# A change to a kernel

A Trainium2 kernel in raw Bass. Each change is traced through the code before it is run; then its result is given, and at the end why.

## The inputs

From the reference program:

~~~python
D_MODEL = 1024
BATCH = 1
SEQ = 256
DEPTH = 1
HEAD_DIM = 64
SB_HEADS = 8
MB_HEADS = 8
SB_WIDTH = SB_HEADS * HEAD_DIM
MB_WIDTH = MB_HEADS * HEAD_DIM
SB_QBLOCK = 128
MB_BLOCK = 256
MB_TOPK = 3
MB_QCHUNK = 64
REL_BUCKETS = 32
REL_MAX_DIST = 128
IN_WIDTH = 3 * SB_WIDTH + 3 * MB_WIDTH + 2 * D_MODEL
N_EXPERTS = 64
N_GROUPS = 8
TOPK_GROUPS = 4
TOPK_EXPERTS = 8
EXPERT_FF = 256
SHARED_FF = 256
ROUTED_SCALE = 2.5
MOE_ROW_BLOCK = 256
N_MOD = 6
EPS = 1e-6
NEG = -1e30
D_CONV = D_MODEL
CONV_WIDTH = 3
MLA_HEADS = 8
QK_NOPE = 128
QK_ROPE = 64
V_HEAD = 128
Q_LORA = 256
KV_LORA = 128
ROPE_THETA = 10000.0
Q_BLOCK = 128
MEM_LEN = 256
MEM_HEADS = 4
MEM_HEAD_DIM = D_MODEL // MEM_HEADS
N_EXPERTS_2 = 16
EXPERT_FF_2 = 1024
CAPACITY_FACTOR = 2
IN_COLS = 3 * D_CONV + Q_LORA + KV_LORA + QK_ROPE + 2 * D_MODEL
_drawn_inputs = setup_inputs
def setup_inputs(seed=0):
    out = dict(first_inputs(seed))
    for name, value in second_inputs(seed + 1).items():
        if name != "x":
            out[name + "_2"] = value
    return out
def setup_inputs(seed=0):
    import zlib
    import numpy as np
    out = dict(_drawn_inputs(seed))
    spreads = {}
    factors = {'norm_mix_g_2': 2.917,
     'conv_b_2': 4.249,
     'q_norm_g_2': 8.0,
     'kv_norm_g_2': 8.0,
     'b_gate_2': 8.0,
     'norm_mem_g_2': 8.0,
     'norm_memkv_g_2': 8.0,
     'norm_moe_g_2': 10.209,
     'norm_final_g_2': 8.031}
    for name, (base, spread) in spreads.items():
        noise = np.random.default_rng([zlib.crc32(name.encode()), seed]).standard_normal(out[name].shape)
        drawn = base * np.exp(spread * noise) if base else spread * noise
        out[name] = __import__('jax').numpy.asarray(drawn.astype(out[name].dtype))
    for name, factor in factors.items():
        out[name] = (out[name] * factor).astype(out[name].dtype)
    return out
~~~

## The kernel

This version passes the check below. Parts that the changes do not touch are left out, as marked.

~~~python
import math
from contextlib import ExitStack
import numpy as np
import concourse.bass as bass
from concourse import mybir
F32 = mybir.dt.float32
F32R = mybir.dt.float32r
I32 = mybir.dt.int32
ALU = mybir.AluOpType
ACT = mybir.ActivationFunctionType
AX = mybir.AxisListType.X
P = 128
D = 1024
KT = D // P
T = 256
# ... lines 16 to 18 left out
HEADS = 8
PAIRS = HEADS // 2
HD = 64
E1, FF1 = 64, 256
# ... lines 23 to 30 left out
STEADY = 18 + 12 * ROUNDS1
PIECES = 8
PIECE_AT = {_p: _u for _u, _p in enumerate((10, 11, 13, 14, 16, 17, 19, 20))}
UP_SH_AT, DOWN_SH_AT = 8, 22
FIRST_SLOT = [3 * _p for _p in range(6)] + [18 + 12 * _i + _m for _i in range(ROUNDS1) for _m in (0, 3, 6)]
GATES = [2] * 6 + [2, 2, 4] * ROUNDS1
REUSED = {FIRST_SLOT[_p] + GATES[_p] + 6: _u // 2 + 1 for _p, _u in PIECE_AT.items() if _u % 2}
# ... lines 38 to 43 left out
MEMH = 4
RING, SLOT = 6, 4096
# ... lines 46 to 51 stand in the diff
    VEC[_name] = (sum(n for _, n in VEC.values()), _rows)
VEC2 = {}
# ... lines 54 to 61 stand in the diff
def shape_tables():
    r = np.arange(P)
    cst = np.zeros((P, C_WIDTH), np.float32)
    cst[:, C_ID:C_ID + P] = np.eye(P)
# ... lines 66 to 72 stand in the diff
    cst[:, C_PIDX] = r
    cst[r, C_SUM1 + r % E1] = 1.0
    cst[r[r % 32 < E2], C_SUM2 + r[r % 32 < E2] % 32] = 1.0
    half = MLA_ROPE // 2
    inv = (1.0 / (10000.0 ** (np.arange(0, MLA_ROPE, 2, dtype=np.float32) / np.float32(MLA_ROPE)))).astype(np.float32)
    ang = np.arange(T, dtype=np.float32)[None, :] * inv[:, None]
    rope = np.zeros((P, R_WIDTH), np.float32)
# ... lines 80 to 98 left out
    order = np.zeros((P, S_WIDTH), np.float32)
# ... lines 100 to 105 left out
    onehot = (np.arange(32)[:, None] == bucket[None, :]).astype(np.float32)
    return {"cst": cst, "rope": rope, "buckets": onehot, "order": order}
ADA_FIRST, ADA = 4, 12
ADA_BEHIND = {2: (4,), 3: (5, 6), 4: (7, 8), 5: (9,)}
ADA_ORDER = (0, 2, 1, 3) + tuple(range(ADA_FIRST, ADA))
IN_A = {}
CHUNKS_A = [("w_ada", 512 * ADA_ORDER[_j], 512, 8) for _j in range(ADA_FIRST)]
for _c in range(10):
    IN_A[_c] = len(CHUNKS_A)
# ... lines 115 to 118 left out
CHUNKS_B = [("w_in_2", 3072, 512, 8), ("w_in_2", 0, 512, 8), ("w_in_2", 512, 512, 8), ("w_uq_2", 0, 1536, 2), ("w_ukv_2", 0, 2048, 1)]
# ... lines 120 to 129 left out
SLOT_A, NA = slots_of(CHUNKS_A, 0)
SLOT_B, NAB = slots_of(CHUNKS_B, NA)
NB = NAB - NA
NU = NA - 1
# ... lines 134 to 175 left out
def build(nc, a, out):
    ctx = ExitStack()
    with ctx:
        def sb(name, shape, dt=F32):
            return ctx.enter_context(nc.sbuf_tensor(name, shape, dt))
        def sem(name):
            return ctx.enter_context(nc.semaphore(name))
# ... lines 183 to 185 left out
        ring = nc.alloc_sbuf_tensor_at("ring", [P, RING, SLOT], F32, offset=ring_place)
        ring_r = nc.alloc_sbuf_tensor_at("ring_r", [P, RING, SLOT], F32R, offset=ring_place)
        NBUF, BUF = 13, KT * T
        sb("arena_place", [P, NBUF * BUF])
        place = nc.sbuf_base - NBUF * BUF * 4
# ... lines 191 to 204 stand in the diff
            return arena_r[:, i * BUF + off:i * BUF + off + n]
        def tiles(i, n=KT):
            return buf(i, n * T).rearrange("p (k t) -> p k t", t=T)
        ident = cst[:, C_ID:C_ID + P]
# ... lines 209 to 215 stand in the diff
        V1 = buf(4).rearrange("p (t f) -> p t f", t=TT)
        G1 = tiles(5, 16)
        merged = tiles(8)
# ... lines 219 to 225 stand in the diff
        ada_rows = [buf(6, 512, 1024), buf(6, 512, 1536)]
        late_rows = [buf(9, 512, 0), buf(9, 512, 512)]
# ... lines 228 to 233 stand in the diff
        mx1 = small[:, 0:4].rearrange("p (i t) -> p i t", i=2)
# ... lines 235 to 248 left out
        wr1 = buf(10, KT * E1).rearrange("p (k e) -> p k e", k=KT)
# ... lines 250 to 254 left out
        Pg1 = buf_r(5, TT * XW, 0).rearrange("p (t c) -> p t c", t=TT)
# ... lines 256 to 268 stand in the diff
        y_s = buf(4, D, 0)
# ... lines 270 to 279 left out
        rope = buf(10, R_WIDTH)
# ... lines 281 to 288 left out
        wr2 = wr2_flat[:, 0:KT * E2].rearrange("p (k e) -> p k e", k=KT)
        gu2_s = rt[:, 1184:1696]
        yn = tiles(4)
# ... lines 292 to 300 left out
        PARTS = {"h1": (tiles_r(0), tiles_r(1)), "O": (tiles_r(2), tiles_r(7)),
                 "merged": (tiles_r(9), tiles_r(8)), "h4": (tiles_r(2), tiles_r(1)), "conv": (tiles_r(2), tiles_r(5)),
                 "mla": (tiles_r(1), tiles_r(6)), "yn": (tiles_r(2), tiles_r(4)), "h5": (tiles_r(3), tiles_r(1)),
                 "mo": (tiles_r(3), tiles_r(2))}
# ... lines 305 to 314 stand in the diff
        mem_normed, mem_moved = sem("memory_normed"), sem("memory_moved")
        kv_in, kv_made, kv_copied = sem("memory_weights_arrived"), sem("memory_piece_made"), sem("memory_piece_copied")
# ... lines 317 to 327 stand in the diff
        bank_free = [sem(f"bank{i}_free") for i in range(BANKS + 1)]
# ... lines 329 to 332 left out
        bias_staged = sem("bias_staged")
        sb_abs, sb_soft, sb_rest, sb_arg, sb_exp, sb_a = (
            sem(n) for n in ("sb_abs_ready", "sb_softplus_ready", "sb_log_rest_ready", "sb_log_a_ready", "sb_exp_ready", "sb_a_ready"))
        at_max, at_exp, at_p_ready = sem("softmax_max_ready"), sem("softmax_exp_ready"), sem("softmax_p_ready")
# ... lines 337 to 340 left out
        x_high, x_low = sem("activation_high_ready"), sem("activation_low_ready")
        again_in = sem("x_arrived_again")
# ... lines 343 to 348 left out
        up_sh_in, up_made, up_copied = (sem(n) for n in ("shared_up_loaded", "shared_up_made", "shared_up_used"))
        y20_done = sem("first_rows_done_moe2")
        y0_done, pT_done, pT_copied, scattered = (sem(n) for n in ("y0_done", "onehot_transposed", "onehot_copied", "scattered"))
        acc_read = sem("accumulators_read")
        down_sh_in = sem("shared_down_arrived")
# ... lines 354 to 364 left out
        block = ctx.enter_context(nc.Block())
        def bank(name):
            return psum[:, AT[name][0], :]
        def full(eng, name):
            eng.wait_ge(bank_full[AT[name][0]], AT[name][1] + 1)
            return bank(name)
        def evacuated(eng, name):
            eng.wait_ge(bank_free[AT[name][0]], AT[name][1] + 1)
        def frees(ins, name):
            ins.then_inc(bank_free[AT[name][0]], 1)
        def where(chunk_id):
            part, n = chunk_id
            chunks, at, base, loads = (CHUNKS_A, SLOT_A, 0, load_a) if part == "a" else (CHUNKS_B, SLOT_B, NA, load_b)
            s = at[n] % RING
            return s, loads[s], 16 * sum(pieces(chunks[m]) for m in range(n + 1) if at[m] % RING == s)
        def pieces(spec):
            return 2 if spec[:3] == ("w_in_2", 3072, 512) else 1
        added = [buf(11, SLOT), buf(9, SLOT)]
        ORDER2 = (0, 1, "first added", "second added", 2, 3, 4, 5)
# ... lines 384 to 396 stand in the diff
                return added[1], load_x[1], 0
            s = (NA + NB + j) % RING
            return ring[:, s, :], load_b[s], sum(pieces(CHUNKS_B[m]) for m in range(len(CHUNKS_B)) if SLOT_B[m] % RING == s)
        def gate_and_up(c, first):
            if first and c == PARTED:
# ... lines 402 to 409 left out
        def _(sp):
            def load(ap, spec, done):
                name, c0, cols, k = spec
                if spec[:3] == ("w_in_2", 3072, 512):
                    dst = ap.rearrange("p (k c) -> p k c", k=k)
                    src = a[name][0].rearrange("(k p) c -> p k c", p=P)
                    sp.dma_start(dst[:, :, 0:448], src[:, :, 3072:3520]).then_inc(done, 16)
                    sp.dma_start(dst[:, :, 448:512], src[:, :, 3456:3520]).then_inc(done, 16)
                elif name == "shared_gate":
                    dst = ap[:, 0:KT * FF1].rearrange("p (k f) -> p k f", k=KT)
                    sp.dma_start(dst, a["w_gate_sh"][0].rearrange("(k p) f -> p k f", p=P)).then_inc(done, 16)
                elif spec == CHUNKS_A[IN_A[0]]:
                    dst = ap.rearrange("p (k c) -> p k c", k=k)
                    for h, landed in enumerate((first_in, done)):
                        sp.dma_start(dst[:, 4 * h:4 * h + 4, :], a[name][0, 512 * h:512 * h + 512, 0:cols].rearrange("(k p) c -> p k c", p=P))\
                          .then_inc(landed, 16)
# ... lines 426 to 439 stand in the diff
                for h in range(2) if c else halves:
# ... lines 441 to 451 stand in the diff
                    full(sp, "shg")
                else:
                    sp.wait_ge(used_a, i + ((NA if m < RING else NU) + m - RING + 1))
            def gate_or_up(m, w, e0, e1, i=0):
                reuse(m)
                c = m % RING
# ... lines 458 to 474 left out
            def quad(m, e, i=0):
                for g, w in enumerate(("w_gate_e", "w_up_e")):
# ... lines 477 to 479 left out
                down(m + 5, e[2], e[3], i)
# ... lines 481 to 495 stand in the diff
                pair(21 + i * 12, es[2:4])
                quad(24 + i * 12, es[4:8])
            extra = sp.value_load(tab_i[0:1, PLANNED + EXTRA:PLANNED + EXTRA + 1], min_val=0, max_val=EXTRA // 4)
# ... lines 499 to 511 stand in the diff
                    dst = gate_and_up(c, first)
                    for g, w in enumerate(("w_exp_gate_2", "w_exp_up_2")):
                        src = a[w][0, i * 4 + (c // 4 + 4 * (not first))].rearrange("(p k) f -> p (k f)", p=P)
                        sp.dma_start(dst[g], src[:, (c % 4) * 2 * FF2:((c % 4) + 1) * 2 * FF2]).then_inc(landed, 16)
                else:
                    f0 = (c - 16) // 2 * 2 * P
                    rows = lambda j: a["w_exp_down_2"][0, i * 4 + (j + 4 * (not first)), f0:f0 + 2 * P, :]
                    if c < LAST_ROWS:
                        dst = place.rearrange("p (e k) -> p e k", e=2)
                        for j in range(2):
                            sp.dma_start(dst[:, j], rows(2 * (c % 2) + j).rearrange("(p k) f -> p (k f)", k=2)).then_inc(landed, 16)
                    else:
# ... lines 524 to 540 stand in the diff
                    sp.wait_ge(used_b, i * 24 + (NB + 24 + c - RING2 + 1))
                    expert2(c, i, False)
# ... lines 543 to 547 left out
        def arrived(eng, chunk_id):
            _, done, value = where(chunk_id)
            eng.wait_ge(done, value)
        def arrived_moe1(eng, m, i=None):
# ... lines 552 to 554 left out
            eng.wait_ge(load_a[s], count if i is None else i * (16 * DMAS[m]) + count)
        def arrived_moe2(eng, i, c, n=0):
            _, landed, base = slot2(c, not n)
            parts = [2] * LAST_ROWS + [4] * (24 - LAST_ROWS)
            same = lambda first, last: sum(parts[m] for m in range(last) if slot2(m, first)[1] is landed)
            if n:
# ... lines 561 to 587 stand in the diff
            def copy_out(name, dst, src=None):
                src = full(act, name) if src is None else src
                frees(A(dst, src, ACT.Copy), name)
            turns_a = [None]
            def high(k, quarters=range(4)):
                if k >= len(SPLIT):
                    return
                for q in quarters:
                    if k == 0 and q == 0:
                        act.wait_ge(first_in, 16)
                    if q == (2 if k == 0 else 0):
# ... lines 599 to 601 left out
                        if part == "a":
                            if m >= RING:
                                act.wait_ge(used_a, m - RING + 1)
                        elif m - NA < RING:
                            act.wait_ge(used_a, turns_a[0] * 6 + (STEADY + m - RING + 1 + NU - NA))
                        else:
                            act.wait_ge(used_b, m - NA - RING + 1)
                    whole, _, hi = split_views(k, q)
                    A(hi, whole, ACT.Copy).then_inc(w_high, 1)
            def x_high_part(name, half):
# ... lines 612 to 617 stand in the diff
            act.wait_ge(x_in, 16)
            for j in range(4):
# ... lines 620 to 626 stand in the diff
                act.wait_ge(act_step, count)
# ... lines 628 to 642 left out
            for c in range(6):
                high(1 + c)
                for j in range(2):
                    nm = f"in{c}_{j}"
                    if c in (0, 1, 3, 4):
                        m = 4 * (c - (c > 2)) + 2 * j
                        if m < 12:
                            act.wait_ge(bias_out, 16)
# ... lines 651 to 658 left out
            for p in range(PAIRS + 1):
# ... lines 660 to 669 left out
                if p < PAIRS:
                    act.wait_ge(sb_abs, 3 * p + 2)
# ... lines 672 to 677 stand in the diff
                          accum_out=sm1[:, i, 1:2]).then_inc(at_exp, 1)
                    nm = f"in{6 + p}_0"
                    copy_out(nm, G1[:, 4 * p:4 * p + 2, :], full(act, nm).rearrange("p (k t) -> p k t", t=T))
                if p == PAIRS:
# ... lines 682 to 685 left out
                if p < PAIRS:
                    high(7 + p, (0, 1))
                    if p:
                        full(act, f"av{p - 1}")
# ... lines 690 to 692 left out
                    nm = f"in{6 + p}_1"
# ... lines 694 to 699 stand in the diff
                act.wait_ge(merged_ready, 2 * half + 2)
# ... lines 701 to 725 left out
            def moe1_pass(p, m, gu, j, i3=0, i12=0, late=0):
                d = 2 if gu == 4 else 1
                act.wait_ge(used_a, i12 + (NU + m + gu))
# ... lines 729 to 733 left out
                if not late and p + i3 == UP_SH_AT:
                    act.wait_ge(up_made, 1)
                    act.wait_ge(mem_normed, 1)
                    A(memM, memN, ACT.Copy).then_inc(mem_moved, 1)
                u = None if late else PIECE_AT.get(p + i3)
                if u is not None:
                    act.wait_ge(kv_made, u + 1)
# ... lines 741 to 748 left out
                act.wait_ge(used_a, i12 + (NU + m + gu + d))
# ... lines 750 to 764 left out
            def squares_of_x(j, done, dst=sq[1]):
                A(dst[:, 2 * j:2 * j + 2, :], xT[:, 2 * j:2 * j + 2, :], ACT.Square).then_inc(done, 1)
            def high_pair(name, j):
                A(PARTS[name][0][:, 2 * j:2 * j + 2, :], hT[:, 2 * j:2 * j + 2, :], ACT.Copy).then_inc(x_high, 1)
            for j in range(4):
                act.wait_ge(acc_read, j + 1)
# ... lines 771 to 776 stand in the diff
                if j % 2 == 0:
                    high(kb + 1, (j, j + 1))
                squares_of_x(j, act_squares)
                for k in (2 * j, 2 * j + 1):
                    ins = A(sq_g[:, k, :], xT[:, k, :], ACT.Square, scale=vcol("final_g", k))
# ... lines 782 to 802 left out
            def latent_exp(s):
                act.wait_ge(at_max, HEADS + s + 1)
# ... lines 805 to 839 left out
            x_high_part("yn", 0)
            high(kb + 15)
            act.wait_ge(merged_ready, 8)
            x_high_part("yn", 1)
            high(kb + 16)
# ... lines 845 to 850 stand in the diff
                act.wait_ge(row_mean, n + 1)
# ... lines 852 to 858 left out
            def memory_exp(s):
                act.wait_ge(at_max, 2 * HEADS + s + 1)
# ... lines 861 to 885 left out
            act.wait_ge(at_max, 2 * HEADS + MEMH + 1)
# ... lines 887 to 895 left out
            act.sem_inc(y20_copied, 1)
            with act.Fori(0, TURNS2) as i:
                for e in range(4):
                    act.wait_ge(used_b, i * 24 + (NB + 4 * e + 4))
# ... lines 900 to 907 left out
            for j in range(4):
                act.wait_ge(acc_read, 5 + j)
                A(sq[1][:, 2 * j:2 * j + 2, :], xT[:, 2 * j:2 * j + 2, :], ACT.Square).then_inc(act_squares, 1)
# ... lines 911 to 919 left out
        def _(dve):
# ... lines 921 to 935 left out
            def x_low_part(name, half):
                hi, lo = PARTS[name]
                for q in (4 * half, 4 * half + 2):
                    k = slice(q, q + 2)
                    dve.wait_ge(x_high, 4 * PART_AT[name] + q // 2 + 1)
                    V.tensor_tensor(lo[:, k, :], WHOLE_X[name][:, k, :], hi[:, k, :].bitcast(F32), ALU.subtract).then_inc(x_low, 1)
            dve.wait_ge(vec_in, 16)
            dve.wait_ge(cst_in, 16)
            V.memset(bias_st[:, T:PAD], NEG).then_inc(bias_staged, 1)
# ... lines 945 to 954 left out
            def mean(n):
# ... lines 956 to 959 left out
                dve.sem_inc(mean_ready, 1)
# ... lines 961 to 970 left out
            def mean_of_parts(name, rstd):
# ... lines 972 to 974 left out
                dve.sem_inc(mean_ready, 1)
# ... lines 976 to 978 left out
            dve.wait_ge(x_in, 16)
# ... lines 980 to 996 left out
            for c in range(6):
# ... lines 998 to 1003 left out
                if c == 2:
                    dve.wait_ge(mem_in, 16)
# ... lines 1006 to 1014 left out
            for p in range(PAIRS + 1):
                h = 2 * p
                if p < PAIRS:
                    full(dve, f"zz{p}")
                    z = psum[:, 0:2, 0:W3]
                    dve.wait_ge(sb_abs, 3 * p + 1)
                    step(V.tensor_scalar(sc_lb, z, HD ** -0.5, 0.0, ALU.mult, ALU.min))
# ... lines 1022 to 1028 stand in the diff
                    frees(V.scalar_tensor_tensor(sc_p[:, :, P:W3], s[:, :, P:W3], HD ** -0.5, biasT[:, h:h + 2, :], ALU.mult, ALU.add),
                          f"ss{p}")
# ... lines 1031 to 1036 left out
                if p < PAIRS:
# ... lines 1038 to 1044 left out
                    dve.wait_ge(at_exp, 2 * p + 2)
# ... lines 1046 to 1052 left out
                if p:
                    ps = full(dve, f"av{p - 1}").rearrange("p (b t) -> p b t", b=2)
                    dve.wait_ge(x_high, 4 * PART_AT["O"] + p)
                    frees(V.tensor_tensor(o_lo[:, p - 1::4, :], ps, o_hi32[:, p - 1::4, :], ALU.subtract), f"av{p - 1}")
                if p < PAIRS:
# ... lines 1058 to 1063 left out
                    dve.sem_inc(sb_arg, 1)
# ... lines 1065 to 1067 left out
            dve.sem_inc(x_low, 4)
# ... lines 1069 to 1088 left out
            dve.wait_ge(again_in, 16)
# ... lines 1090 to 1125 left out
            dve.sem_inc(route_ready, 1)
            dve.wait_ge(act_func, 9)
            step(V.tensor_scalar(lg, lg, 1.0, None, ALU.add))
# ... lines 1129 to 1135 stand in the diff
            for g in range(TT * GROUPS):
# ... lines 1137 to 1184 left out
            dve.sem_inc(route_ready, 1)
# ... lines 1186 to 1228 left out
            dve.wait_ge(order_in, 16)
# ... lines 1230 to 1252 left out
            dve.sem_inc(route_ready, 1)
# ... lines 1254 to 1266 left out
            dve.sem_inc(route_ready, 1)
# ... lines 1268 to 1358 left out
            def add_accumulated(j, gate):
                if gate is None:
                    dve.wait_ge(scattered2, 4 * TURNS2 + j + 1)
                else:
                    dve.wait_ge(scattered, j + 1)
# ... lines 1364 to 1374 left out
            def low_pair(name, j):
                hi, lo = PARTS[name]
                k = slice(2 * j, 2 * j + 2)
                dve.wait_ge(x_high, 4 * PART_AT[name] + j + 1)
                V.tensor_tensor(lo[:, k, :], WHOLE_X[name][:, k, :], hi[:, k, :].bitcast(F32), ALU.subtract).then_inc(x_low, 1)
            def low_gained(j):
                hi, lo = PARTS["h4"]
                dve.wait_ge(x_high, 4 * PART_AT["h4"] + j + 1)
# ... lines 1383 to 1385 left out
                ins.then_inc(x_low, 1)
# ... lines 1387 to 1427 left out
            dve.sem_inc(q_scaled, 1)
# ... lines 1429 to 1436 left out
            dve.wait_ge(rope_in, 16)
# ... lines 1438 to 1520 left out
            for j in range(4):
# ... lines 1522 to 1526 left out
                V.tensor_tensor(yn[:, 2 * j:2 * j + 2, :], yn[:, 2 * j:2 * j + 2, :], g, ALU.add).then_inc(merged_ready, 1)
# ... lines 1528 to 1548 left out
            def row_mean_of(name, n):
# ... lines 1550 to 1552 left out
                dve.sem_inc(row_mean, 1)
# ... lines 1554 to 1567 left out
            for h in range(MEMH):
                ps = full(dve, f"mO{h}").rearrange("p (k t) -> p k t", t=T)
                dve.wait_ge(x_high, 4 * PART_AT["mo"] + h + 1)
# ... lines 1571 to 1573 left out
            dve.sem_inc(x_low, 4)
# ... lines 1575 to 1606 left out
            dve.sem_inc(route_ready, 1)
# ... lines 1608 to 1614 left out
            for ahead in (g2_copied, aT2_ready, y21_copied):
                dve.sem_inc(ahead, 1)
            with dve.Fori(0, TURNS2) as i:
# ... lines 1618 to 1642 left out
                dve.wait_ge(used_b, i * 24 + (NB + 24))
# ... lines 1644 to 1654 left out
            dve.sem_inc(row_mean, 1)
# ... lines 1656 to 1662 left out
        def _(pe):
# ... lines 1664 to 1674 left out
            def product(ps_of, w, x, arriving=None, gives=None):
# ... lines 1676 to 1678 left out
                for k in range(nk):
                    if (k0 + k) % 2 == 0:
                        pe.wait_ge(x_low, 4 * PART_AT[name] + (k0 + k) // 2 + 1)
# ... lines 1682 to 1728 left out
            def chunk(part, n, whole=True):
                name, _, cols, k = (CHUNKS_A if part == "a" else CHUNKS_B)[n]
# ... lines 1731 to 1737 left out
                return v(ring_r[:, (s + 1) % RING, :]), v(ring_r[:, s, :])
            chunk_a = lambda n, cols=None: chunk("a", n)
            chunk_b = lambda n, cols=None: chunk("b", n)
            def used(sem_, slots=2):
# ... lines 1742 to 1748 stand in the diff
            def columns(n, place=None, rows=None, gives=None):
                evacuated(pe, f"ada{n}")
# ... lines 1751 to 1757 left out
            def modulation(n, place, gives=None):
# ... lines 1759 to 1769 left out
                if ADA_FIRST < n < ADA - 2:
                    columns(n - 1, gives=(used_a, 1)).then_inc(mod_full, 1)
# ... lines 1772 to 1792 left out
            def project_by_halves(w):
                hi, lo = PARTS["h1"]
                for half in range(2):
                    for j in range(2):
                        name = f"in0_{j}"
                        ps = bank(name) if half else start(name)
                        for t in range(2):
                            c = slice((2 * j + t) * P, (2 * j + t + 1) * P)
                            for k in range(4 * half, 4 * half + 4):
                                if j == 0 and t == 0 and k % 2 == 0:
                                    pe.wait_ge(x_low, 4 * PART_AT["h1"] + k // 2 + 1)
# ... lines 1804 to 1852 left out
            for p in range(PAIRS):
                start(f"zz{p}")
                q, k = [QK[r, p, :] for r in halves], [QK[r, 4 + p, :] for r in halves]
                for i in range(2):
                    ins = mm(psum[:, i, 0:T], k[i][:, 0:P], q[i], start=True, stop=True)
                    if p and i == 0:
                        ins.then_inc(used_a, 2)
# ... lines 1860 to 1937 left out
            pe.wait_ge(wr1_in, 16)
# ... lines 1939 to 2035 left out
            def memory_piece(u):
# ... lines 2037 to 2049 left out
                ins.then_inc(kv_made, 1)
            def shared_down():
                pe.wait_ge(down_sh_in, 16)
# ... lines 2053 to 2055 left out
            def moe1_pass(p, m, j, kind, prev, i3=0, turn_i=None, copied=None, nxt=None, turned_next=None, late=0):
# ... lines 2057 to 2071 left out
                for g in range(2):
# ... lines 2073 to 2084 left out
                    ins.then_inc(used_a, gu // 2)
# ... lines 2086 to 2120 left out
                if not late and p + i3 == UP_SH_AT:
                    pe.wait_ge(up_sh_in, 16)
# ... lines 2123 to 2130 left out
                for half in range(2):
# ... lines 2132 to 2138 left out
                    if half:
                        ins.then_inc(used_a, d)
# ... lines 2141 to 2184 left out
            for j in range(4):
                scatter1(2, 2 * j, 2 * j + 2).then_inc(scattered, 1)
# ... lines 2187 to 2190 left out
            for q in range(4):
                pe.wait_ge(x_low, 4 * PART_AT["h4"] + q + 1)
# ... lines 2193 to 2243 left out
            for j in range(4):
                ps = start(f"kn{j}")
                for t in range(2):
                    c0 = (2 * j + t) * HK
                    ins = mm(ps[:, t * T:(t + 1) * T], w[:, 0, c0:c0 + MLA_NOPE], low[:, 2, :], start=True, stop=True)
                    if j == 0 and t == 0:
                        ins.then_inc(used_b, 1)
# ... lines 2251 to 2256 left out
            pe.wait_ge(rope_in, 16)
            perm = rope[:, R_PERM:R_PERM + P]
            for j in range(3):
# ... lines 2260 to 2262 left out
                for n, m in enumerate((4 + 2 * j, 5 + 2 * j) if j < 2 else (3,)):
                    ins = mm(ps[:, n * T:(n + 1) * T], perm, low[:, m, :], start=True, stop=True)
                    if j == 0 and n == 0:
                        ins.then_inc(used_b, 1)
# ... lines 2267 to 2287 left out
            def latent_turn(h, gives=None):
                pe.wait_ge(at_p_ready, HEADS + h + 1)
# ... lines 2290 to 2348 left out
            def memory_turn(h, gives=None):
                pe.wait_ge(at_p_ready, 2 * HEADS + h + 1)
# ... lines 2351 to 2385 left out
            for t in range(TT):
                if t:
                    ins.then_inc(used_b, 2)
# ... lines 2389 to 2418 left out
            pe.wait_ge(wr2_in, 16)
# ... lines 2420 to 2473 left out
            pe.sem_inc(pwT2_done, 1)
            pe.sem_inc(scattered2, 4)
            def moe2_turn(i, n):
# ... lines 2477 to 2481 left out
                for e in range(4):
# ... lines 2483 to 2487 left out
                    for c in range(4 * e, 4 * e + 4):
# ... lines 2489 to 2499 left out
                        ins.then_inc(used_b, 1)
# ... lines 2501 to 2518 left out
                for c in range(16, LAST_ROWS, 2):
# ... lines 2520 to 2523 left out
                    down_products(c - 15, lambda e: pair[e // 2][:, e % 2, 1]).then_inc(used_b, 2)
                for c in range(LAST_ROWS, 24):
                    arrived_moe2(pe, i, c, n)
                    w = slot2(c, not n)[0].rearrange("p (e f) -> p e f", e=4)
                    down_products(c - 16, lambda e: w[:, e]).then_inc(used_b, 1)
# ... lines 2529 to 2556 left out
                    done(ins, "row7")
# ... lines 2558 to 2565 stand in the diff
                vectors[0:32, off + r0:off + r0 + n] = rows.T
            else:
                vectors[:, off + r0:off + r0 + n] = rows.reshape(n, P).T
    columns = lambda v: v[0].T.reshape(KT, P, T).transpose(1, 0, 2).reshape(P, KT * T)
    return {**rest, "vectors": vectors, "x_columns": columns(rest.pop("x")), "mem_columns": columns(rest.pop("mem_2"))}
_OUTS = [((1, T, D), "float32")]
def kernel(**inputs):
    import numpy as _np
# ... lines 2574 to 2580 stand in the diff
        arrays[f"in_{name}_dram"] = x
        aps[name] = nc.dram_tensor(f"in_{name}_dram", x.shape, _mybir.dt.from_np(x.dtype), kind="ExternalInput").ap()
    out = nc.dram_tensor("out_0_dram", _OUTS[0][0], _mybir.dt.from_np(_np.dtype(_OUTS[0][1])), kind="ExternalOutput").ap()
# ... lines 2584 to 2586 left out
~~~

## The check

Each version is built for the chip and then run in the instruction-level simulator with its race detector on. The run must end, and the outputs must be finite and agree with the reference within bounds. A version can fail by a data race, a semaphore race, a deadlock, NaN or inf, wrong values, a read of memory that it has not written, or a refusal by the build. The simulator fills memory that was never written with NaN and refuses most reads of bytes that still belong to an earlier tile.

## Change 1, to the kernel above

~~~diff
--- before.py
+++ after.py
@@ -46,6 +46,7 @@
 RING2 = 8
 BANKS = 7
 PAD = 383
+ROWS_BIAS = 16
 VEC = {}
 for _name, _rows in (("c", 8), ("b_ada", 48), ("norm1_g", 8), ("norm2_g", 8), ("final_g", 8), ("norm_mix_g_2", 8),
                      ("norm_mem_g_2", 8), ("norm_memkv_g_2", 8), ("norm_moe_g_2", 8), ("norm_final_g_2", 8)):
@@ -54,8 +55,10 @@
 for _name, _rows in (("b_gate_2", 16), ("conv_w_2", 24), ("conv_b_2", 8), ("q_norm_g_2", 2), ("kv_norm_g_2", 1),
                      ("rel_bias", 8)):
     VEC2[_name] = (sum(n for _, n in VEC2.values()), _rows)
-C_ID, C_BEFORE, C_ONES, C_BEFORE2, C_AFTER, C_IOTA, C_SEL, C_PIDX, C_SUM1, C_SUM2 = 0, 128, 256, 384, 512, 640, 768, 769, 770, 834
-C_WIDTH = 850
+VEC2_AT = sum(n for _, n in VEC.values())
+VEC_WIDTH = VEC2_AT + sum(n for _, n in VEC2.values())
+C_ID, C_BEFORE, C_ONES, C_AFTER, C_IOTA, C_SEL, C_PIDX, C_SUM1, C_SUM2 = 0, 128, 256, 384, 512, 640, 641, 642, 706
+C_WIDTH = 722
 S_MUL, S_KEY, S_CAP, S_MULR, S_KEYR, S_RANK = 0, 1, 2, 3, 3 + E1, 3 + 2 * E1
 S_WIDTH = S_RANK + PLANNED
 R_COS, R_SIN, R_PERM, R_WIDTH = 0, 256, 512, 640
@@ -66,7 +69,6 @@
     before = (r[:, None] < r[None, :]).astype(np.float32)
     cst[:, C_BEFORE:C_BEFORE + P] = before
     cst[:, C_ONES:C_ONES + P] = 1.0
-    cst[:, C_BEFORE2:C_BEFORE2 + P] = before
     cst[:, C_AFTER:C_AFTER + P] = before.T
     cst[:, C_IOTA:C_IOTA + P] = r[None, :]
     cst[::32, C_SEL] = 1.0
@@ -191,14 +193,14 @@
         arena = nc.alloc_sbuf_tensor_at("arena", [P, NBUF * BUF], F32, offset=place)
         arena_r = nc.alloc_sbuf_tensor_at("arena_r", [P, NBUF * BUF], F32R, offset=place)
         cst = sb("constants", [P, C_WIDTH])
-        vec = sb("vectors", [P, 256])
+        vec = sb("vectors", [P, VEC_WIDTH])
         mod = sb("mod", [P, 48])
         items = sb("items", [P, 2, TT, ITEMS])
         small = sb("small", [P, 64])
-        rbias = sb("router_bias_rows", [P, E1])
+        added_place = sb("added_place", [P, SLOT])
         tab_i = sb("item_table", [1, ITEMS], I32)
         psum = ctx.enter_context(nc.psum_tensor("psum", [P, 8, 512], F32))
-        bias_table = nc.dram_tensor("bias_table", (HEADS, PAD), F32, kind="Internal").ap()
+        bias_table = nc.dram_tensor("bias_table", (HEADS, ROWS_BIAS, PAD), F32, kind="Internal").ap()
         def buf(i, n=BUF, off=0):
             return arena[:, i * BUF + off:i * BUF + off + n]
         def buf_r(i, n=BUF, off=0):
@@ -209,7 +211,6 @@
         before = cst[:, C_BEFORE:C_BEFORE + P]
         after = cst[:, C_AFTER:C_AFTER + P]
         ones = cst[:, C_ONES:C_ONES + P]
-        mask3 = cst[:, C_BEFORE:C_BEFORE + 3 * P]
         iota = cst[:, C_IOTA:C_IOTA + P]
         xT, hT = tiles(0), tiles(1)
         QK = tiles(2, 16)
@@ -219,7 +220,8 @@
         memK, memV = tiles(11), buf(12).rearrange("p (t f) -> p t f", t=TT)
         memN, memM = memK, tiles(1)
         sq, sq_g, sq_mem = [tiles(8), tiles(9)], tiles(7), tiles(12)
-        kv_w = [[buf(i).rearrange("p (k c) -> p k c", k=4) for i in (4, 7)] for c in range(PIECES // 2)]
+        kv_w = [[buf(i).rearrange("p (k c) -> p k c", k=4) for i in (4,)] + [added_place[:, 0:BUF].rearrange("p (k c) -> p k c", k=4)]
+                for c in range(PIECES // 2)]
         up_sh = buf(12).rearrange("p (k f) -> p k f", k=KT)
         csil = buf(6, 8, 256)
         cs32 = items.rearrange("p a t i -> p (a t i)")[:, 0:256].rearrange("p (k c) -> p k c", k=KT)
@@ -228,6 +230,8 @@
         onehot = buf(6, T, 768)
         bias_st = buf(2, PAD)[0:HEADS, :]
         biasT = buf(10).rearrange("p (h c) -> p h c", h=HEADS)
+        def bias_rows(p0):
+            return bass.AP(bias_table.tensor, P - 1 - p0, [[PAD - 1, ROWS_BIAS], [PAD * ROWS_BIAS, HEADS], [1, T]])
         W3 = 3 * P
         sc_L, sc_lb, sc_a, sc_p, sc_pT = (buf(8, 2 * W3, 2 * i * W3).rearrange("p (h c) -> p h c", h=2) for i in range(5))
         sc_lr = sc_L
@@ -256,13 +260,14 @@
         Pw1 = [buf(5, T, (3 + i) * T).rearrange("p (t c) -> p t c", t=TT) for i in range(3)]
         PT1 = [buf_r(9, T, (4 + i) * T) for i in range(3)]
         order = buf(10, S_WIDTH, 1536)
+        rbias = buf(10, E1, 1792)
         rT = buf(10, 512, 512)
         y_hi, y_lo = buf_r(6, D, 0), buf_r(6, D, D)
         y_hi32 = y_hi.bitcast(F32)
         sil1, aT1 = buf(10, 256, 1024), buf(10, 256, 1280)
         wslot = small[:, 48:51]
         xg = buf(3, KT * P).rearrange("p (k c) -> p k c", k=KT)
-        down_sh = buf(7).rearrange("p (k c) -> p k c", k=2)
+        down_sh = added_place[:, BUF:SLOT].rearrange("p (k c) -> p k c", k=2)
         shg_s, sha = (buf(10, 512, o).rearrange("p (k t) -> p k t", t=T) for o in (0, 512))
         rt = buf(7)
         gu_s = buf(5, 512, 1536)
@@ -305,10 +310,10 @@
         WHOLE_X = {"h1": hT, "merged": merged, "h4": hT, "conv": gbT, "mla": oT, "yn": yn, "h5": hT}
         PART_AT = {x: i for i, x in enumerate(PARTS)}
         def vcol(name, k):
-            table, off = (VEC, 0) if name in VEC else (VEC2, P)
+            table, off = (VEC, 0) if name in VEC else (VEC2, VEC2_AT)
             return vec[:, off + table[name][0] + k:off + table[name][0] + k + 1]
         def vcols(name):
-            table, off = (VEC, 0) if name in VEC else (VEC2, P)
+            table, off = (VEC, 0) if name in VEC else (VEC2, VEC2_AT)
             return vec[:, off + table[name][0]:off + table[name][0] + table[name][1]]
         vec_in, x_in, mem_in, cst_in = sem("vectors_arrived"), sem("x_arrived"), sem("mem_arrived"), sem("constants_arrived")
         tables_in, x_squared = sem("small_tables_arrived"), sem("x_squared")
@@ -317,11 +322,13 @@
         bias_out, bias_in = sem("bias_rows_written"), sem("bias_table_arrived")
         order_in = sem("order_constants_arrived")
         wr1_in, rope_in, wr2_in = sem("router1_arrived"), sem("rope_arrived"), sem("router2_arrived")
+        rbias_in = sem("router_bias_arrived")
         out_done = sem("output_written")
         load_a = [sem(f"ring_slot{i}_loaded_a") for i in range(RING)]
         load_b = [sem(f"ring_slot{i}_loaded_b") for i in range(RING)]
         load_x = [sem(f"added_slot{i}_loaded") for i in range(RING2 - RING)]
         first_in = sem("first_input_half_loaded")
+        load_ahead = sem("block_ahead_loaded")
         load_once, load_parted = sem("first_turn_slot_loaded"), sem("first_turn_parted_slot_loaded")
         used_a, used_b = sem("chunks_used_a"), sem("chunks_used_b")
         bank_full = [sem(f"bank{i}_full") for i in range(BANKS + 1)]
@@ -384,13 +391,16 @@
         once = buf(5, SLOT)
         parted = (buf(8), buf(1))
         LAST_ROWS = 22
-        ONCE, PARTED = RING2, RING2 + 1
+        AHEAD, ONCE, PARTED = 0, RING2 + 1, RING2 + 2
+        AHEAD_BEFORE = 9
         def slot2(c, first):
+            if first and c == AHEAD:
+                return added_place, load_ahead, 0
             if first and c == ONCE:
                 return once, load_once, 0
             if first and c == PARTED:
                 return None, load_parted, 0
-            j = ORDER2[(c - 2 * (not first or c > PARTED)) % RING2]
+            j = ORDER2[(c - 1 - 2 * (not first or c > PARTED)) % RING2]
             if j == "first added":
                 return added[0], load_x[0], 0
             if j == "second added":
@@ -426,14 +436,6 @@
                 else:
                     sp.dma_start(ap[:, 0:k * cols].rearrange("p (k c) -> p k c", k=k),
                                  a[name][0, :, c0:c0 + cols].rearrange("(k p) c -> p k c", p=P)).then_inc(done, 16)
-            sp.dma_start(vec[:, :], a["vectors"]).then_inc(vec_in, 16)
-            sp.dma_start(xT, a["x_columns"].rearrange("p (k t) -> p k t", t=T)).then_inc(x_in, 16)
-            for n, spec in enumerate(CHUNKS_A):
-                if SLOT_A[n] >= RING:
-                    sp.wait_ge(used_a, SLOT_A[n] - RING + 1)
-                load(ring[:, SLOT_A[n] % RING, :], spec, load_a[SLOT_A[n] % RING])
-                if n == IN_A[3]:
-                    sp.dma_start(memN, a["mem_columns"].rearrange("p (k t) -> p k t", t=T)).then_inc(mem_in, 16)
             def memory_weights(c, halves=()):
                 if c:
                     sp.wait_ge(kv_made, 2 * c)
@@ -441,11 +443,23 @@
                     src = a["w_mem_kv_2"][0, 512 * h:512 * h + 512, 512 * c:512 * c + 512]
                     sp.dma_start(kv_w[c][h], src.rearrange("(k p) c -> p k c", p=P))\
                       .then_inc(kv_in, 16)
+            sp.dma_start(vec[:, :], a["vectors"]).then_inc(vec_in, 16)
+            sp.dma_start(xT, a["x_columns"].rearrange("p (k t) -> p k t", t=T)).then_inc(x_in, 16)
+            for n, spec in enumerate(CHUNKS_A):
+                if SLOT_A[n] >= RING:
+                    sp.wait_ge(used_a, SLOT_A[n] - RING + 1)
+                load(ring[:, SLOT_A[n] % RING, :], spec, load_a[SLOT_A[n] % RING])
+                if n == IN_A[9]:
+                    memory_weights(0, (0, 1))
+                    sp.dma_start(up_sh, a["w_up_sh"][0].rearrange("(k p) f -> p k f", p=P)).then_inc(up_sh_in, 16)
+                    sp.dma_start(down_sh, a["w_down_sh"][0].rearrange("(k p) c -> p k c", p=P)).then_inc(down_sh_in, 16)
+                if n == IN_A[3]:
+                    sp.dma_start(memN, a["mem_columns"].rearrange("p (k t) -> p k t", t=T)).then_inc(mem_in, 16)
+                    sp.wait_ge(bias_out, 16)
+                    for p0 in range(0, P, ROWS_BIAS):
+                        sp.dma_start(biasT[p0:p0 + ROWS_BIAS], bias_rows(p0)).then_inc(bias_in, 16)
             def reuse(m):
-                if REUSED.get(m) == PIECES // 2:
-                    sp.wait_ge(kv_made, PIECES)
-                    sp.dma_start(down_sh, a["w_down_sh"][0].rearrange("(k p) c -> p k c", p=P)).then_inc(down_sh_in, 16)
-                elif m in REUSED:
+                if m in REUSED and REUSED[m] < PIECES // 2:
                     memory_weights(REUSED[m])
             def released(m, i):
                 if m == RING - 1:
@@ -481,15 +495,11 @@
             def experts(col, n):
                 at = lambda j: slice(col + j, col + j + 1) if isinstance(col, int) else bass.ds(col + j, 1)
                 return [sp.value_load(tab_i[0:1, at(j)], min_val=0, max_val=E1 - 1) for j in range(n)]
-            full(sp, f"av{PAIRS - 1}")
-            memory_weights(0, (0,))
-            sp.dma_start(up_sh, a["w_up_sh"][0].rearrange("(k p) f -> p k f", p=P)).then_inc(up_sh_in, 16)
             pair(0, (E1 - 4, E1 - 3))
             pair(3, (E1 - 2, E1 - 1))
             sp.wait_ge(table_ready, 1)
             for j in range(4):
                 pair(6 + 3 * j, [sp.value_load(tab_i[0:1, 4 + 2 * j + h:5 + 2 * j + h], min_val=0, max_val=E1 - 1) for h in range(2)])
-            memory_weights(0, (1,))
             for i in range(ROUNDS1):
                 es = experts(i * 8 + 12, 8)
                 pair(18 + i * 12, es[0:2])
@@ -499,13 +509,6 @@
             turns = sp.snap(extra + 1)
             with sp.Fori(0, turns) as i:
                 quad(STEADY, experts(i * 4 + (PLANNED - 4), 4), i * 6)
-            for n, spec in enumerate(CHUNKS_B):
-                m = SLOT_B[n] - NA
-                if m < RING:
-                    sp.wait_ge(used_a, turns * 6 + (NU + STEADY + m - RING + 1))
-                else:
-                    sp.wait_ge(used_b, m - RING + 1)
-                load(ring[:, SLOT_B[n] % RING, :], spec, load_b[SLOT_B[n] % RING])
             def expert2(c, i, first):
                 place, landed, _ = slot2(c, first)
                 if c < 16:
@@ -524,17 +527,26 @@
                         dst = place.rearrange("p (e f) -> p e f", e=4)
                         for j in range(4):
                             sp.dma_start(dst[:, j], rows(j).rearrange("(p k) f -> p k f", k=2)[:, c % 2]).then_inc(landed, 16)
-            for c in range(24):
+            for n, spec in enumerate(CHUNKS_B):
+                if n == AHEAD_BEFORE:
+                    expert2(AHEAD, 0, True)
+                m = SLOT_B[n] - NA
+                if m < RING:
+                    sp.wait_ge(used_a, turns * 6 + (NU + STEADY + m - RING + 1))
+                else:
+                    sp.wait_ge(used_b, m - RING + 1)
+                load(ring[:, SLOT_B[n] % RING, :], spec, load_b[SLOT_B[n] % RING])
+            for c in range(AHEAD + 1, 24):
                 if c == ONCE:
                     full(sp, "mla3")
                 elif c == PARTED:
                     full(sp, "gN3")
                 elif c > PARTED:
-                    sp.wait_ge(used_b, NB + c - RING2 - 1 + 2 * (c > 2 * RING2 + 1))
-                elif ORDER2[c] in ("first added", "second added"):
+                    sp.wait_ge(used_b, NB + c - RING2 - 1 + 2 * (c > PARTED + RING2))
+                elif ORDER2[c - 1] in ("first added", "second added"):
                     full(sp, "mO3")
                 else:
-                    sp.wait_ge(used_b, NB + ORDER2[c] - RING + 1)
+                    sp.wait_ge(used_b, NB + ORDER2[c - 1] - RING + 1)
                 expert2(c, 0, True)
             with sp.Fori(0, TURNS2 - 1) as i:
                 for c in range(24):
@@ -561,27 +573,6 @@
                 eng.wait_ge(landed, i * (16 * same(False, 24)) + 16 * (base + same(True, 24) + same(False, c + 1)))
             else:
                 eng.wait_ge(landed, 16 * (base + same(True, c + 1)))
-        @block.gpsimd
-        def _(pool):
-            pool.dma_start(onehot[0:32, :], a["buckets"]).then_inc(tables_in, 16)
-            pool.dma_start(rbias[:, :], a["router_bias"][0:1, :].to_broadcast([P, E1])).then_inc(tables_in, 16)
-            pool.wait_ge(bias_staged, 2)
-            pool.dma_start(bias_table, bias_st).then_inc(bias_out, 16)
-            pool.wait_ge(bias_out, 16)
-            arrived(pool, ("a", IN_A[0]))
-            for p in range(P):
-                pool.dma_start(biasT[p:p + 1], bias_table[:, P - 1 - p:P - 1 - p + T].unsqueeze(0)).then_inc(bias_in, 16)
-            evacuated(pool, "in9_1")
-            pool.dma_start(xT, a["x_columns"].rearrange("p (k t) -> p k t", t=T)).then_inc(again_in, 16)
-            pool.wait_ge(at_exp, HEADS)
-            pool.dma_start(wr1, a["w_router"][0].rearrange("(k p) e -> p k e", p=P)).then_inc(wr1_in, 16)
-            full(pool, f"av{PAIRS - 1}")
-            pool.dma_start(order, a["order"]).then_inc(order_in, 16)
-            pool.wait_ge(scattered, 4)
-            pool.dma_start(rope, a["rope"]).then_inc(rope_in, 16)
-            pool.wait_ge(x_low, 4 * PART_AT["yn"] + 4)
-            evacuated(pool, "mix0")
-            pool.dma_start(wr2, a["w_router_2"][0].rearrange("(k p) e -> p k e", p=P)).then_inc(wr2_in, 16)
         @block.scalar
         def _(act):
             A = nc.scalar.activation
@@ -612,6 +603,7 @@
                 for q in (4 * half, 4 * half + 2):
                     k = slice(q, q + 2)
                     A(PARTS[name][0][:, k, :], WHOLE_X[name][:, k, :], ACT.Copy).then_inc(x_high, 1)
+            act.dma_start(onehot[0:32, :], a["buckets"]).then_inc(tables_in, 16)
             act.dma_start(cst[:, :], a["cst"]).then_inc(cst_in, 16)
             act.wait_ge(vec_in, 16)
             A(csil, vcols("c"), ACT.Silu).then_inc(csil_ready, 1)
@@ -620,7 +612,8 @@
                 A(sq[1][:, 2 * j:2 * j + 2, :], xT[:, 2 * j:2 * j + 2, :], ACT.Square).then_inc(x_squared, 1)
             copy_out("rel", bias_st[:, 0:T], full(act, "rel")[0:HEADS, 0:T])
             evacuated(act, "rel")
-            act.sem_inc(bias_staged, 1)
+            act.wait_ge(bias_staged, 1)
+            act.dma_start(bias_table, bias_st.unsqueeze(1).to_broadcast([HEADS, ROWS_BIAS, PAD])).then_inc(bias_out, 16)
             def rms_act(count, rstd):
                 act.wait_ge(mean_ready, count)
                 A(rstd, rstd, ACT.Ln).then_inc(act_step, 1)
@@ -672,6 +665,10 @@
                     act.wait_ge(cst_in, 16)
                     A(sc_L, sc_L, ACT.Ln, bias=ones[:, 0:1]).then_inc(sb_abs, 1)
                     act.wait_ge(at_max, 2 * p + 2)
+                    if p == PAIRS - 1:
+                        act.dma_start(wr1, a["w_router"][0].rearrange("(k p) e -> p k e", p=P)).then_inc(wr1_in, 16)
+                        act.dma_start(order, a["order"]).then_inc(order_in, 16)
+                        act.dma_start(rbias, a["router_bias"][0:1, :].to_broadcast([P, E1])).then_inc(rbias_in, 16)
                     for i in range(2):
                         A(sc_p[:, i, 0:P], sc_p[:, i, 0:P], ACT.Exp, bias=mx1[:, i, 0:1], accum_out=sm1[:, i, 0:1])
                         A(sc_p[:, i, P:W3], sc_p[:, i, P:W3], ACT.Exp, bias=mx1[:, i, 1:2],
@@ -694,6 +691,7 @@
                     copy_out(nm, G1[:, 4 * p + 2:4 * p + 4, :], full(act, nm).rearrange("p (k t) -> p k t", t=T))
             high(11, (2, 3))
             evacuated(act, "in9_1")
+            act.dma_start(xT, a["x_columns"].rearrange("p (k t) -> p k t", t=T)).then_inc(again_in, 16)
             for q in (0, 2, 1, 3):
                 A(G1[:, 4 * q:4 * q + 4, :], G1[:, 4 * q:4 * q + 4, :], ACT.Sigmoid).then_inc(gates_ready, 1)
             for half in range(2):
@@ -771,6 +769,8 @@
                 for k in (2 * j, 2 * j + 1):
                     ins = A(PARTS["h4"][0][:, k, :], xT[:, k, :], ACT.Copy, scale=g_both[:, k:k + 1])
                 ins.then_inc(x_high, 1)
+                if j == 3:
+                    act.dma_start(rope, a["rope"]).then_inc(rope_in, 16)
                 if j < 2:
                     high(kb, (2 + j,))
             for j in range(4):
@@ -845,6 +845,8 @@
             high(kb + 17)
             for j in range(4):
                 act.wait_ge(u5_ready, j + 1)
+                if j == 0:
+                    act.dma_start(wr2, a["w_router_2"][0].rearrange("(k p) e -> p k e", p=P)).then_inc(wr2_in, 16)
                 high_pair("h5", j)
                 squares_of_x(j, mix_squares)
             def row_rstd_act(n):
@@ -1022,7 +1024,7 @@
                     full(dve, f"ss{p}")
                     s = psum[:, 2:4, 0:W3]
                     if p == 0:
-                        dve.wait_ge(bias_in, 16 * P)
+                        dve.wait_ge(bias_in, 16 * (P // ROWS_BIAS))
                     else:
                         full(dve, f"pT{p - 1}")
                     V.scalar_tensor_tensor(sc_p[:, :, 0:P], s[:, :, 0:P], HD ** -0.5, biasT[:, h:h + 2, P:T], ALU.mult, ALU.add)
@@ -1129,7 +1131,7 @@
             after_step()
             step(V.reciprocal(sc, lg))
             after_step()
-            dve.wait_ge(tables_in, 32)
+            dve.wait_ge(rbias_in, 16)
             for t in range(TT):
                 step(V.tensor_tensor(ch[:, t * E1:(t + 1) * E1], sc[:, t * E1:(t + 1) * E1], rbias[:, :], ALU.add))
             after_step()
@@ -1742,7 +1744,7 @@
                 pe.sem_inc(sem_, slots)
             pe.wait_ge(cst_in, 16)
             pe.wait_ge(vec_in, 16)
-            pe.wait_ge(tables_in, 32)
+            pe.wait_ge(tables_in, 16)
             ps = start("rel")
             done(mm(ps[0:HEADS, 0:T], vcols("rel_bias")[0:32, :], onehot[0:32, :], start=True, stop=True), "rel")
             sel_col = cst[:, C_SEL:C_SEL + 1]
@@ -2558,8 +2560,8 @@
             assert opened == JOBS + JOBS2, [x for x in zip(opened, JOBS + JOBS2) if x[0] != x[1]][:3]
 def laid_out(inputs):
     rest = {n: np.asarray(v) for n, v in inputs.items()}
-    vectors = np.zeros((P, 2 * P), np.float32)
-    for table, off in ((VEC, 0), (VEC2, P)):
+    vectors = np.zeros((P, VEC_WIDTH), np.float32)
+    for table, off in ((VEC, 0), (VEC2, VEC2_AT)):
         for name, (r0, n) in table.items():
             rows = rest.pop(name)
             if name == "rel_bias":
@@ -2574,7 +2576,7 @@
     import concourse.bacc as _bacc
     from concourse import mybir as _mybir
     from concourse.bass_utils import run_bass_kernel_spmd as _run
-    nc = _bacc.Bacc("TRN2", target_bir_lowering=False, num_devices=1)
+    nc = _bacc.Bacc("TRN2", target_bir_lowering=False, num_devices=1, dynamic_dma_scratch_size=1024)
     arrays, aps = {}, {}
     for name, value in {**laid_out(inputs), **shape_tables()}.items():
         x = _np.ascontiguousarray(value)
~~~

### Trace

1. The hunks in order.
   - Constants: `ROWS_BIAS = 16`; packed `VEC2_AT`, `VEC_WIDTH`; `C_BEFORE2` and `mask3` removed.
   - SBUF: `vec` shrinks, `rbias` moves into buf 10, and `added_place` [P, 4096] is new. `bias_table` gains 16 copies per head.
   - `kv_w`: half 0 in buf 4, half 1 in `added_place[:, 0:BUF]` (was buf 7). `down_sh` goes to `added_place[:, BUF:SLOT]` (was buf 7).
   - `bias_rows`: a diagonal access pattern. New semaphores are `rbias_in` and `load_ahead`.
   - `slot2`: the AHEAD chunk 0, with ring positions shifted by one.
   - SP: the weight loads, `up_sh` and `down_sh` move into the CHUNKS_A loop at `IN_A[9]`; bias loads at `IN_A[3]`. `full(sp, f"av{PAIRS - 1}")` is removed. Expert chunk 0 is issued inside the CHUNKS_B loop.
   - The GpSimd block is removed; its DMAs move to act and SP.
   - Wait counts change on `bias_in`, `tables_in` and `rbias_in`.
   - `laid_out` repacks; the scratch size becomes 1024.

2. Vector widths. VEC is 8 + 48 + 8·8 = 120, and VEC2 is 16 + 24 + 8 + 2 + 1 + 8 = 59, so `VEC_WIDTH` is 179. Host layout, `vcol` and `vcols` all use offset 120. Constants run 0, 128, 256, 384, 512, 640, 641, 642, 706, and 706 + 16 = 722 = `C_WIDTH`. These agree.

3. Space, in bytes per partition. `added_place` adds 16384. The constants save 128·4 = 512, the vectors 77·4 = 308, and `rbias` 256, for 1076 in all. Net growth is 15308. The scratch falls from the 16 KiB that the Trainium skill gives as the SWDGE descriptor carveout to 1024, which frees 15360. That covers the growth with 52 bytes over; rounding each tensor to 32 bytes gives 16384 − 1056 = 15328, still below 15360. No GpSimd DMA is left in the printed lines to need the old scratch.

4. Bias path. Could `bias_table` be written before its source is ready? Act copies `rel` into `bias_st`, waits `evacuated(act, "rel")`, which that copy's completion raises, then waits `bias_staged` for the DVE memset of the tail. Both parts are complete before the DMA. SP waits `bias_out` 16 before reading. In `bias_rows(p0)`, row i starts at 127 − p0 + 382·i = 383·i + (127 − p0 − i): copy i at offset 127 − p, as before. With p0 = 112, i = 15 the offset within a row is 0; at p = 0 the last element is 127 + 255 = 382, inside 383. Eight DMAs give 128 = 16·(128 // 16). The count is met exactly.

5. Could SP's `bias_out` wait at `IN_A[3]` deadlock? The producer needs the `rel` matmul, `cst`, `vec` and `onehot`; the first three waits of PE are for DMAs from act and SP already issued earlier. Nothing in that chain needs a chunk after `IN_A[3]`. It closes.

6. Small tables on act. `wr1`, `order` and `rbias` go to buf 10, where `biasT` lived, at p = 3 after `at_max >= 8`. DVE's adds for pair 3 read `biasT` ahead of producing those maxima, so the last bias read is over. `rope` goes to buf 10 after `acc_read` 4, at the end of the first expert stage. The `wr2` target lies in left-out lines. The `xT` reload keeps the wait on `in9_1`. `tables_in` now has one increment of 16, and PE waits 16; DVE waits `rbias_in` 16 before reading `rbias`.

7. The moved SP loads. Before: `full(sp, f"av{PAIRS - 1}")`, that is av3, then `memory_weights(0, (0,))`. After, at `n == IN_A[9]`: `memory_weights(0, (0, 1))`. With c = 0 there is no `kv_made` wait, and the loop `for h in range(2) if c else halves` issues h = 0 and h = 1. Target h = 0 is `kv_w[0][0]` = `buf(4)`, all 2048 columns. Target h = 1 is the new `added_place`, which has no earlier user.

8. Who else owns buf 4 then? `V1 = buf(4).rearrange("p (t f) -> p t f", t=TT)`: 2 × 1024 columns, the values of both attentions (512 + 512), the whole buffer. Pair products `av0` to `av3` consume values; each follows its pair's softmax. The question is whether the loop's ring wait holds SP until av3 has read V1.

9. The only wait in front is `sp.wait_ge(used_a, SLOT_A[n] - RING + 1)` for chunk `IN_A[9]`. It asks for the release of the slot six positions back. With `used(sem_, slots=2)` and `ring_r[:, (s + 1) % RING, :]` beside `ring_r[:, s, :]`, a split chunk takes two slots, so that is three chunks back. `ADA_BEHIND` puts nothing behind chunks 6 to 8, so three back is `IN_A[6]`; with single slots it would be earlier still. In the pair loop, `zz{p}`'s first matmul does `ins.then_inc(used_a, 2)` for p = 1, 2, 3, so releases advance while the pairs run.

10. Run it. Pair 0: no increment from zz0. Pair 1: zz1 adds 2, which fits the release of chunk 6. Pair 2: zz2 adds 2. Pair 3: zz3 adds 2, and av3 can only come after pair 3's scores, maxima and exponentials. If zz1 releases chunk 6, SP loads chunk 9 and at once issues the DMA into buf 4 with av1, av2 and av3 still to read V1. Even if chunk 6's release fell to zz2, av3 would still be ahead. The exact PE placement of the in-products is left out, but chunk 9 itself must land before `in9_0`, which act copies in its p = 3 iteration, before its p = 4 handling.

11. Does another guard order the DMA? The old wait on av3 is gone from the SP path. `kv_in` orders only consumers after the load. DMAs and engines reach SBUF through separate ports, and the Trainium skill states that engines synchronize only through semaphores, with unsynchronised access to the same memory a real hazard. So the write into buf 4 and the PE reads of V1 are unordered.

12. The other moved targets. `up_sh` is buf 12, earlier `sq_mem`, whose norm work sits at c = 2 to 5. `added_place` is reused by the AHEAD load before CHUNKS_B number 9, after waits on `used_a` past the last turn, hence behind the PE stream that reads `kv_w` and `down_sh`. The `slot2` shift and SP's `ORDER2[c - 1]` use the same origin: c = 1 maps to index 0. These add no earlier fault from the printed lines.

13. Weighing: layout, space, bias and counts hold. The early load of the memory weights over V1 loses its av3 wait and follows from the ring count alone. The forecast is a data race on buf 4 between the SP load and the attention value products; wrong numbers would only be its consequence.

Verdict before the run: it fails with a data race (chance of passing: 7 in 100).

### Result

The version failed with a data race.

~~~text
RaceCondition: Single-core race (core 0)
READ(arena_51) without proper synchronization with prior op WRITE(arena_51) that updates memory_weights_arrived to 16, but this READ only waited on memory_weights_arrived >= 0. The prior op is SDMA packets on HWDGE queue of SP (qSPDynamicHW) engines 0,1,2,3,4,5,6,7,8,9,10,11,12,13,14,15 (#32 on engine 0).
Prior Instruction I-104 :  SP DMACopy out=[dt.float32@arena_51_set+8192:[[26624, 128], [512, 4], [1, 512]]] in=[dt.float32@in_w_mem_kv_2_dram_set:[[2048, 128], [262144, 4], [1, 512]]] queue=qSPDynamicHW mode=Copy oob_is_err=True cce_op=AluOpType.bypass single_packet=False ant_dge_precooked=True  update:S[memory_weights_arrived]+=16
Current Instruction I-5847 :  PE Matmult wait:S[bank2_free]>=6 out=[dt.float32@psum_set+3072:[[4096, 64], [1, 256]]] in=[dt.float32@arena_51_set+17920:[[26624, 128], [1, 256]], dt.float32@arena_51_set+8192:[[26624, 128], [1, 64]]] start_tensor_calc=True stop_tensor_calc=False tile_size=(128, 64) tile_position=(0, 0) 
~~~

## Trying a fix

Steps 7 to 11 found this. `memory_weights_arrived` is `kv_in`; I-104 writes `buf(4)` (4 · 2048 = 8192, four rows of 512), and PE's I-5847 reads 64 columns of `V1` there. The load needs the `av3` wait back, outside the chunk loop.

~~~diff
--- before.py
+++ after.py
@@ -451,5 +451,4 @@
                 load(ring[:, SLOT_A[n] % RING, :], spec, load_a[SLOT_A[n] % RING])
                 if n == IN_A[9]:
-                    memory_weights(0, (0, 1))
                     sp.dma_start(up_sh, a["w_up_sh"][0].rearrange("(k p) f -> p k f", p=P)).then_inc(up_sh_in, 16)
                     sp.dma_start(down_sh, a["w_down_sh"][0].rearrange("(k p) c -> p k c", p=P)).then_inc(down_sh_in, 16)
@@ -496,4 +495,6 @@
                 at = lambda j: slice(col + j, col + j + 1) if isinstance(col, int) else bass.ds(col + j, 1)
                 return [sp.value_load(tab_i[0:1, at(j)], min_val=0, max_val=E1 - 1) for j in range(n)]
+            full(sp, f"av{PAIRS - 1}")
+            memory_weights(0, (0, 1))
             pair(0, (E1 - 4, E1 - 3))
             pair(3, (E1 - 2, E1 - 1))
~~~

`full(sp, f"av{PAIRS - 1}")` orders the write after the last value product. Placed behind the loop, it holds back no chunk that the pairs need, and the kernel before the change waited there. Both halves keep their order on `kv_in`, with the same total; `up_sh` and `down_sh` stay early in `buf(12)` and the upper half of `added_place`. The main risk is a second race in another moved load, such as `up_sh`, `rope` or expert chunk 0, whose guards rest partly on left-out lines. Chance of passing: 72 in 100.

The patched version passed the check.

The run confirms that the patch closes the reported race, and that the early `up_sh` and `down_sh` loads pass with it; the patched version was not run on a chip. The patch cures the fault but adds more order than needed: half 1, into the lower part of `added_place`, which has no earlier user, now waits for `av3` too. Putting `full` and `memory_weights` behind `pair(3, (E1 - 2, E1 - 1))` was not run.

## Why change 1 failed

The deciding rule is a skill page's: engines synchronize only through semaphores. Before the change, `full(sp, f"av{PAIRS - 1}")` held this load until the last value product. The ring wait on `used_a` counts released weight slots, not reads of V1. A chip could be harmed, since the weights can replace attention values before PE reads them.

The trace in hindsight. Steps 7 to 11 decided it and hold: buf 4 belongs to `V1`, the av3 wait went, and the ring count does not stand in for it. The result settles the overlap and the missing order. Step 10 named av1 to av3 as still to read under its assumption about zz1; the reported read is of V1's first 64 columns, so likely even `av0` was unordered. Steps 8 to 10 leaned on left-out lines for V1's contents and the slot accounting. The pass agrees in the simulator with the space, bias and count findings of steps 2 to 6. It agrees with step 12 as well: the patched version keeps the early `up_sh` load into buf 12, and no race was reported there.

To carry over. When a load is moved ahead of a wait that stood before it, list every live view of each destination buffer, and check that what remains in front orders the load after their last accesses, directly or through other waits; a count of free ring slots alone does not show that.
